# Reworking the kernel's opening: warm-up matmuls, load order, gain broadcast, rope-angle preparation and the first index projection schedule

A Trainium2 kernel in Tile, reviewed for correctness before it was run.

## The reference

~~~python
import jax, jax.numpy as jnp
from jax import lax
import numpy as np
D_MODEL = 1024
BATCH = 1
SEQ = 512
DEPTH = 2
CHUNK = 64
N_MIXERS = 2
ROPE_THETA = 500000.0
EPS = 1e-6
A_HEADS = 16
A_KV_HEADS = 4
A_HEAD_DIM = 64
A_ROT = A_HEAD_DIM // 4
IDX_HEADS = 8
IDX_DIM = 64
IDX_ROT = IDX_DIM // 4
IDX_TOPK_MAX = 256
IDX_WEIGHT_SCALE = (IDX_HEADS ** -0.5) * (IDX_DIM ** -0.5)
A_QBLK = CHUNK
A_IN = A_HEADS * A_HEAD_DIM + 2 * A_KV_HEADS * A_HEAD_DIM + IDX_HEADS * IDX_DIM + IDX_DIM + IDX_HEADS
B_HEADS = 16
B_NOPE = 64
B_ROPE = 32
B_V = 64
B_Q_LORA = 384
B_KV_LORA = 256
B_QBLK = 128
B_IN = B_Q_LORA + B_KV_LORA + B_ROPE
D_FF = 4 * D_MODEL
N_A = (DEPTH + 1) // 2
N_B = DEPTH // 2
kernel_name = 'chunk_causal_dsa_mla_hybrid'
def rms_norm(x, g):
    xf = x.astype(jnp.float32)
    y = xf * lax.rsqrt(jnp.mean(xf * xf, axis=-1, keepdims=True) + EPS)
    return (y * g.astype(jnp.float32)).astype(x.dtype)
def rope_angles(positions, rot_dim):
    inv = ROPE_THETA ** (-jnp.arange(0, rot_dim, 2, dtype=jnp.float32) / rot_dim)
    ang = positions.astype(jnp.float32)[..., None] * inv
    return jnp.cos(ang), jnp.sin(ang)
def apply_rope(x, cos, sin):
    half = x.shape[-1] // 2
    x1 = x[..., :half].astype(jnp.float32)
    x2 = x[..., half:].astype(jnp.float32)
    c = cos[:, :, None, :]
    s = sin[:, :, None, :]
    return jnp.concatenate([x1 * c - x2 * s, x2 * c + x1 * s], axis=-1).astype(x.dtype)
def partial_rope(x, cos, sin, rot):
    return jnp.concatenate([apply_rope(x[..., :rot], cos, sin), x[..., rot:]], axis=-1)
def dsa_mixer(h, w_in, w_out, cos_a, sin_a, cos_i, sin_i):
    bsz, seq, _ = h.shape
    f32 = jnp.float32
    n_q = A_HEADS * A_HEAD_DIM
    n_kv = A_KV_HEADS * A_HEAD_DIM
    n_qi = IDX_HEADS * IDX_DIM
    cuts = [n_q, n_q + n_kv, n_q + 2 * n_kv, n_q + 2 * n_kv + n_qi, n_q + 2 * n_kv + n_qi + IDX_DIM]
    proj = h @ w_in
    q, k, v, qi, ki, wi = jnp.split(proj, cuts, axis=-1)
    q = partial_rope(q.reshape(bsz, seq, A_HEADS, A_HEAD_DIM), cos_a, sin_a, A_ROT)
    k = partial_rope(k.reshape(bsz, seq, A_KV_HEADS, A_HEAD_DIM), cos_a, sin_a, A_ROT)
    v = v.reshape(bsz, seq, A_KV_HEADS, A_HEAD_DIM)
    qi = partial_rope(qi.reshape(bsz, seq, IDX_HEADS, IDX_DIM), cos_i, sin_i, IDX_ROT)
    ki = partial_rope(ki[:, :, None, :], cos_i, sin_i, IDX_ROT)[:, :, 0, :]
    wi = wi.astype(f32) * IDX_WEIGHT_SCALE
    top_k = min(IDX_TOPK_MAX, seq // 4)
    group = A_HEADS // A_KV_HEADS
    scale = A_HEAD_DIM ** -0.5
    key_pos = jnp.arange(seq)
    def block(i):
        start = i * A_QBLK
        qb = lax.dynamic_slice_in_dim(q, start, A_QBLK, axis=1)
        qib = lax.dynamic_slice_in_dim(qi, start, A_QBLK, axis=1)
        wib = lax.dynamic_slice_in_dim(wi, start, A_QBLK, axis=1)
        q_pos = start + jnp.arange(A_QBLK)
        chunk_end = (q_pos // CHUNK + 1) * CHUNK
        logits = jnp.einsum('bthd,bsd->bths', qib, ki, preferred_element_type=f32)
        score = jnp.einsum('bths,bth->bts', jax.nn.relu(logits), wib)
        visible = key_pos[None, :] < chunk_end[:, None]
        score = jnp.where(visible[None], score, -jnp.inf)
        _, sel = lax.top_k(score, top_k)
        sel_ok = sel < chunk_end[None, :, None]
        flat = sel.reshape(bsz, A_QBLK * top_k)[:, :, None, None]
        kg = jnp.take_along_axis(k, flat, axis=1).reshape(bsz, A_QBLK, top_k, A_KV_HEADS, A_HEAD_DIM)
        vg = jnp.take_along_axis(v, flat, axis=1).reshape(bsz, A_QBLK, top_k, A_KV_HEADS, A_HEAD_DIM)
        qg = qb.reshape(bsz, A_QBLK, A_KV_HEADS, group, A_HEAD_DIM)
        s = jnp.einsum('btgrd,btkgd->btgrk', qg, kg, preferred_element_type=f32) * scale
        s = jnp.where(sel_ok[:, :, None, None, :], s, -jnp.inf)
        p = jax.nn.softmax(s, axis=-1)
        o = jnp.einsum('btgrk,btkgd->btgrd', p.astype(vg.dtype), vg, preferred_element_type=f32)
        return o.reshape(bsz, A_QBLK, A_HEADS * A_HEAD_DIM).astype(h.dtype)
    o = lax.map(block, jnp.arange(seq // A_QBLK))
    o = jnp.moveaxis(o, 0, 1).reshape(bsz, seq, A_HEADS * A_HEAD_DIM)
    return o @ w_out
def mla_mixer(h, w_in, q_norm, kv_norm, w_q_up, w_kv_up, w_out, cos_b, sin_b):
    bsz, seq, _ = h.shape
    f32 = jnp.float32
    proj = h @ w_in
    cq, ckv, kr = jnp.split(proj, [B_Q_LORA, B_Q_LORA + B_KV_LORA], axis=-1)
    cq = rms_norm(cq, q_norm)
    ckv = rms_norm(ckv, kv_norm)
    qf = (cq @ w_q_up).reshape(bsz, seq, B_HEADS, B_NOPE + B_ROPE)
    q_nope, q_rope = qf[..., :B_NOPE], apply_rope(qf[..., B_NOPE:], cos_b, sin_b)
    kr = apply_rope(kr[:, :, None, :], cos_b, sin_b)[:, :, 0, :]
    kv = (ckv @ w_kv_up).reshape(bsz, seq, B_HEADS, B_NOPE + B_V)
    k_nope, v = kv[..., :B_NOPE], kv[..., B_NOPE:]
    scale = (B_NOPE + B_ROPE) ** -0.5
    key_pos = jnp.arange(seq)
    def block(i):
        start = i * B_QBLK
        qn = lax.dynamic_slice_in_dim(q_nope, start, B_QBLK, axis=1)
        qr = lax.dynamic_slice_in_dim(q_rope, start, B_QBLK, axis=1)
        s = (jnp.einsum('bthd,bshd->bhts', qn, k_nope, preferred_element_type=f32)
             + jnp.einsum('bthd,bsd->bhts', qr, kr, preferred_element_type=f32)) * scale
        q_pos = start + jnp.arange(B_QBLK)
        chunk_end = (q_pos // CHUNK + 1) * CHUNK
        mask = key_pos[None, :] < chunk_end[:, None]
        s = jnp.where(mask[None, None], s, -jnp.inf)
        p = jax.nn.softmax(s, axis=-1)
        o = jnp.einsum('bhts,bshd->bthd', p.astype(v.dtype), v, preferred_element_type=f32)
        return o.reshape(bsz, B_QBLK, B_HEADS * B_V).astype(h.dtype)
    o = lax.map(block, jnp.arange(seq // B_QBLK))
    o = jnp.moveaxis(o, 0, 1).reshape(bsz, seq, B_HEADS * B_V)
    return o @ w_out
def squared_relu_mlp(h, w_up, w_down):
    a = jax.nn.relu(h @ w_up)
    return (a * a) @ w_down
def setup_inputs(seed: int = 0) -> dict:
    key = jax.random.key(seed)
    ks = jax.random.split(key, 20)
    f32 = jnp.float32
    def nrm(k, shape, fan_in):
        return jax.random.normal(k, shape, f32) * (fan_in ** -0.5)
    def gain(k, shape):
        return 1.0 + 0.02 * jax.random.normal(k, shape, f32)
    x = jax.random.normal(ks[0], (BATCH, SEQ, D_MODEL), f32)
    starts = jax.random.randint(ks[1], (BATCH, 1), 0, 64, dtype=jnp.int32) * CHUNK
    positions = (starts + jnp.arange(SEQ, dtype=jnp.int32)[None, :]).astype(jnp.int32)
    return {
        'x': x,
        'positions': positions,
        'attn_norm': gain(ks[2], (DEPTH, D_MODEL)),
        'mlp_norm': gain(ks[3], (DEPTH, D_MODEL)),
        'a_w_in': nrm(ks[4], (N_A, D_MODEL, A_IN), D_MODEL),
        'a_w_out': nrm(ks[5], (N_A, A_HEADS * A_HEAD_DIM, D_MODEL), A_HEADS * A_HEAD_DIM),
        'b_w_in': nrm(ks[6], (N_B, D_MODEL, B_IN), D_MODEL),
        'b_q_norm': gain(ks[7], (N_B, B_Q_LORA)),
        'b_kv_norm': gain(ks[8], (N_B, B_KV_LORA)),
        'b_w_q_up': nrm(ks[9], (N_B, B_Q_LORA, B_HEADS * (B_NOPE + B_ROPE)), B_Q_LORA),
        'b_w_kv_up': nrm(ks[10], (N_B, B_KV_LORA, B_HEADS * (B_NOPE + B_V)), B_KV_LORA),
        'b_w_out': nrm(ks[11], (N_B, B_HEADS * B_V, D_MODEL), B_HEADS * B_V),
        'mlp_w_up': nrm(ks[12], (DEPTH, D_MODEL, D_FF), D_MODEL),
        'mlp_w_down': nrm(ks[13], (DEPTH, D_FF, D_MODEL), D_FF),
        'final_norm': gain(ks[14], (D_MODEL,)),
    }
def reference(x, positions, attn_norm, mlp_norm, a_w_in, a_w_out, b_w_in, b_q_norm, b_kv_norm,
              b_w_q_up, b_w_kv_up, b_w_out, mlp_w_up, mlp_w_down, final_norm):
    cos_a, sin_a = rope_angles(positions, A_ROT)
    cos_i, sin_i = rope_angles(positions, IDX_ROT)
    cos_b, sin_b = rope_angles(positions, B_ROPE)
    for i in range(DEPTH):
        h = rms_norm(x, attn_norm[i])
        j = i // N_MIXERS
        if i % N_MIXERS == 0:
            x = x + dsa_mixer(h, a_w_in[j], a_w_out[j], cos_a, sin_a, cos_i, sin_i)
        else:
            x = x + mla_mixer(h, b_w_in[j], b_q_norm[j], b_kv_norm[j], b_w_q_up[j],
                              b_w_kv_up[j], b_w_out[j], cos_b, sin_b)
        h = rms_norm(x, mlp_norm[i])
        x = x + squared_relu_mlp(h, mlp_w_up[i], mlp_w_down[i])
    return rms_norm(x, final_norm)
_drawn_inputs = setup_inputs
def setup_inputs(seed=0):
    import zlib
    import numpy as np
    out = dict(_drawn_inputs(seed))
    spreads = {}
    factors = {'b_q_norm': 8.0, 'b_kv_norm': 8.0, 'final_norm': 2.852}
    for name, (base, spread) in spreads.items():
        noise = np.random.default_rng([zlib.crc32(name.encode()), seed]).standard_normal(out[name].shape)
        drawn = base * np.exp(spread * noise) if base else spread * noise
        out[name] = __import__('jax').numpy.asarray(drawn.astype(out[name].dtype))
    for name, factor in factors.items():
        out[name] = (out[name] * factor).astype(out[name].dtype)
    return out
~~~

## The kernel before

This version passed the check below.

Parts that the change does not touch are left out, as marked.

~~~python
import math
from contextlib import ExitStack
import numpy as np
import concourse.bass as bass
import concourse.tile as tile
from concourse import mybir
from concourse._compat import with_exitstack
from concourse.masks import make_identity
F32 = mybir.dt.float32
F32R = mybir.dt.float32r
I32 = mybir.dt.int32
AF = mybir.ActivationFunctionType
OP = mybir.AluOpType
PSUM = bass.MemoryType.PSUM
P = 128
D = 1024
S = 512
NT = S // P
KD = D // P
CHUNK = 64
EPS = 1e-6
THETA = 500000.0
A_HEADS = 16
A_KV = 4
HD = 64
A_ROT = 16
IDX_HEADS = 8
IDX_SCALE = (IDX_HEADS ** -0.5) * (64 ** -0.5)
TOPK = 128
QI0, KI0, WI0 = 1536, 2048, 2112
B_HEADS = 16
B_NOPE = 64
B_ROPE = 32
B_QL = 384
B_KVL = 256
B_IN = B_QL + B_KVL + B_ROPE
DFF = 4096
NEG = -1.0e30
FILL = -1.5 * 2.0 ** 127
TAKEN = -1.75 * 2.0 ** 127
RAWS = 3
WBUFS = 5
class Weights:
    def __init__(self, nc, raws, parts, ones):
        self.nc, self.raws, self.parts, self.ones = nc, raws, parts, ones
        self.items, self.raw, self.done = [], [], []
        self.taken = 0
    def add(self, src, a, n, engs="ap", heads=None):
        self.items.append((src, a, n, engs, heads))
    def quarters(self, w, n):
# ... lines 51 to 54 left out
        def load():
            for i in range(4):
                t = self.quads.tile([P, k * n], F32, name="quad", tag="quad", bufs=4)
# ... lines 58 to 66 left out
        for fn, early in ((load, True), (made(1, (0, 1, 0), (1, 3, 1)), False), (made(1, (1, 3, 0)), False),
                          (made(1, (1, 2, 1)), False), (made(0), False), (made(2), False), (made(3), False)):
            self.items.append((fn, k, n, "ap", early))
    def ahead(self, n):
        while len(self.done) < min(self.taken + n, len(self.items)):
            self.convert()
    def rows(self, w, c0, c1, nk, engs="ap"):
        n = c1 - c0
        per = 1024 // n
# ... lines 76 to 78 left out
    def fetch(self):
        i = len(self.raw)
        if i < len(self.items):
# ... lines 82 to 85 left out
            raw = self.raws.tile([P, a * n], F32, name=f"w{i}_raw", tag="raw")
            self.nc.sync.dma_start(raw.rearrange("p (a n) -> p a n", a=a), src)
            self.raw.append(raw)
    def convert(self):
# ... lines 90 to 101 left out
        hi = self.parts.tile([P, a * n], F32R, name=f"w{i}_hi", tag="whi")
        lo = self.parts.tile([P, a * n], F32R, name=f"w{i}_lo", tag="wlo")
# ... lines 104 to 110 left out
        for v, h, l in views:
# ... lines 112 to 119 left out
            if callable(src):
                for c in range(0, a * n, 512):
                    cs = slice(c, c + 512)
                    nc.gpsimd.tensor_sub(l[:, cs], v[:, cs], h[:, cs].bitcast(F32))
            else:
                (nc.gpsimd if engs[1] == "p" else nc.vector).tensor_sub(l, v, h.bitcast(F32))
        r = lambda t: t.rearrange("p (a n) -> p a n", a=a)
        self.done.append((r(hi), r(lo)))
        while len(self.raw) < min(len(self.done) + RAWS, len(self.items)):
            self.fetch()
    def take(self, count=1, held=0):
        out = []
        for n in range(count):
# ... lines 133 to 136 left out
        while len(self.done) < min(self.taken + WBUFS - count - held, len(self.items)):
            self.convert()
        return out
class Plan:
    def __init__(self):
        self.steps = {}
        self.fill = []
    def at(self, step, rank, fn):
        self.steps.setdefault(step, []).append((rank, len(self.steps[step]) if step in self.steps else 0, fn))
    def filler(self, step, rate, gen):
        self.fill.append((step, rate, gen))
# ... lines 148 to 150 left out
    def run(self):
        first, last = min(self.steps), max(self.steps)
        credit = 0.0
        for s in range(first, last + 1):
            self.step(s)
            if self.fill and self.fill[0][0] <= s:
                credit = min(credit + self.fill[0][1], 1.9)
            while credit >= 1.0 and self.fill and self.fill[0][0] <= s:
                if next(self.fill[0][2], "end") == "end":
                    self.fill.pop(0)
                else:
                    credit -= 1.0
        for _, _, gen in self.fill:
# ... lines 164 to 167 left out
def trunk(ctx: ExitStack, tc: tile.TileContext, x, positions, attn_norm, mlp_norm, a_w_in, a_w_out,
# ... lines 169 to 171 left out
    const = ctx.enter_context(tc.tile_pool(name="const", bufs=1))
    raws = ctx.enter_context(tc.tile_pool(name="raws", bufs=RAWS))
    parts = ctx.enter_context(tc.tile_pool(name="parts", bufs=WBUFS))
    psum = ctx.enter_context(tc.tile_pool(name="psum", bufs=1, space=PSUM))
    def bank(name, i):
        return psum.tile([P, 512], F32, name=name, tag=f"bank{i}")
    class Banks:
        def __init__(self, *ids):
            self.ids, self.n = ids, 0
        def __call__(self, name):
            self.n += 1
            return bank(name, self.ids[(self.n - 1) % len(self.ids)])
    def mm3(ps, lh, ll, rh, rl, first, last):
        nc.tensor.matmul(ps, lh, rh, start=first, stop=False)
        nc.tensor.matmul(ps, lh, rl, start=False, stop=False)
        nc.tensor.matmul(ps, ll, rh, start=False, stop=last)
    smask = const.tile([P, 512], F32, name="smask")
    nc.vector.memset(smask[:, 0:P], 0.0)
    nc.vector.memset(smask[:, P:512], 0.0)
    with tc.high_priority(400):
        rest = bank("rest", 7)
        for _ in range(7):
            nc.tensor.matmul(rest[:, 0:P], smask[:, 0:P], smask[:, 0:P], start=True, stop=True)
    ones = const.tile([P, 1], F32, name="ones")
    nc.vector.memset(ones, 1.0)
    neghalf = const.tile([P, 1], F32, name="neghalf")
    nc.vector.memset(neghalf, -0.5)
    lead = const.tile([P, 72], F32, name="lead")
    nc.gpsimd.memset(lead, 0.0)
    nc.gpsimd.memset(lead[:, 64:65], -3.25)
    table = const.tile([P, 2], F32, name="table")
    nc.scalar.activation(table[:, 0:1], ones, AF.Sin)
    W = Weights(nc, raws, parts, ones)
    W.rows(a_w_in[0][0:P], 1536, 1828, 1)
    W.rows(a_w_in[0][P:3 * P], 1536, 1828, 2)
    W.rows(a_w_in[0][3 * P:6 * P], 1536, 1828, 3, "av")
    W.rows(a_w_in[0][6 * P:8 * P], 1536, 1828, 2)
    W.rows(a_w_in[0], 1828, 2120, KD)
    W.rows(a_w_in[0], 1024, 1536, KD)
    W.rows(a_w_in[0], 0, 512, KD)
    W.rows(a_w_in[0], 512, 1024, KD)
    W.rows(a_w_out[0], 0, D, KD)
    FB = 512
    NB = DFF // FB
    def mlp_weights(i):
        def up(b):
            for c in range(FB // 256):
                c0 = b * FB + c * 256
                W.rows(mlp_w_up[i], c0, c0 + 256, KD)
        def down(b):
            W.rows(mlp_w_down[i][b * FB:(b + 1) * FB, :], 0, D, FB // P)
        up(0)
        for b in range(1, NB):
# ... lines 225 to 227 left out
    def group_weights(g):
        engs = ("av", "ap", "pp", "pp")[g]
        W.rows(b_w_q_up[0], g * 384, (g + 1) * 384, 3, engs)
        W.add(b_w_kv_up[0][:, g * 512:(g + 1) * 512].rearrange("(k p) c -> p k c", p=P), 2, 512, engs, 4)
    def quarter_weights(q):
        W.rows(b_w_out[0][q * 256:(q + 1) * 256, :], 0, D, 2, "pp")
    mlp_weights(0)
    W.rows(b_w_in[0], 0, 336, KD, "av")
    W.rows(b_w_in[0], 336, B_IN, KD, "av")
    for g in range(3):
        group_weights(g)
# ... lines 239 to 243 left out
    ht = ctx.enter_context(tc.tile_pool(name="ht", bufs=1, reuse_waits="tile"))
    pad = ctx.enter_context(tc.tile_pool(name="pad", bufs=1))
    tail = pad.tile([P, 40], F32, name="tail")
    nc.gpsimd.memset(tail, 0.0)
    def gain(pool, row, n, tag="gain"):
        g = pool.tile([P, n], F32, name="gain", tag=tag)
        nc.sync.dma_start(g, bass.AP(tensor=row.tensor, offset=row.offset, ap=[[0, P], [1, n]]))
        return g
    xt = [const.tile([P, D], F32, name=f"x{t}") for t in range(NT)]
    g_row = ht.tile([1, D], F32, name="g_row", tag="h", bufs=2)
    nc.scalar.dma_start(g_row, attn_norm[0:1])
    for t in (1, 2, 3, 0):
        for c in range(2 if t == 1 else 1):
            cs = slice(c * 512, (c + 1) * 512) if t == 1 else slice(0, D)
            nc.sync.dma_start(xt[t][:, cs], x[0, t * P:(t + 1) * P, cs])
        W.fetch()
        if t == 1:
            W.fetch()
    posi = ht.tile([NT, P], I32, name="posi", tag="gain")
    nc.sync.dma_start(posi, positions.rearrange("o (t p) -> (o t) p", p=P))
    one_row = const.tile([1, P], F32, name="one_row")
    nc.vector.memset(one_row, 1.0)
    g_first = [bank("g_ps", c) for c in range(2)]
    for c in range(2):
        nc.tensor.matmul(g_first[c], one_row, g_row[:, c * 512:(c + 1) * 512], start=True, stop=True)
    ident = const.tile([P, P], F32, name="ident")
    make_identity(nc, ident)
    nc.gpsimd.memset(smask[0:CHUNK, 512 - CHUNK:512], NEG)
    ropeC, ropeS = {}, {}
    def rope_tables():
        with tc.tile_pool(name="trig", bufs=1) as tp:
            nf = {"a": A_ROT // 2, "b": B_ROPE // 2}
            n = nf["a"] + nf["b"]
            inv = tp.tile([P, n], F32, name="inv")
            j = 0
            for key, rot in (("a", A_ROT), ("b", B_ROPE)):
                e = -np.arange(0, rot, 2, dtype=np.float32) / np.float32(rot)
                for v in np.power(np.float32(THETA), e):
                    nc.gpsimd.memset(inv[:, j:j + 1], float(v))
                    j += 1
            posf = tp.tile([NT, P], F32, name="posf")
            nc.vector.tensor_copy(posf, posi)
            ps = bank("pos_ps", 4)
            nc.tensor.transpose(ps[:, :NT], posf, ident[:NT, :NT])
            pos = tp.tile([P, NT], F32, name="pos")
            nc.vector.tensor_copy(pos, ps[:, :NT])
            ang = tp.tile([P, 2, NT, n], F32, name="ang")
            for t in range(NT):
                nc.vector.tensor_scalar(ang[:, 0, t, :], inv, pos[:, t:t + 1], None, op0=OP.mult)
            c1 = 6.28125
            c2 = float(np.float32(round((2 * math.pi - c1) * 2 ** 22) / 2 ** 22))
            c3 = float(np.float32(2 * math.pi - c1 - c2))
            big = float(1.5 * 2 ** 23)
            k = tp.tile([P, 2, NT, n], F32, name="turns")
            nc.vector.tensor_scalar(k[:, 0], ang[:, 0], float(1 / (2 * math.pi)), None, op0=OP.mult)
            nc.vector.tensor_scalar(k[:, 1], k[:, 0], 0.25, None, op0=OP.add)
            nc.vector.tensor_scalar(k, k, big, None, op0=OP.add)
            nc.vector.tensor_scalar(k, k, -big, None, op0=OP.add)
            nc.vector.tensor_copy(ang[:, 1], ang[:, 0])
            for c in (c1, c2, c3):
                nc.vector.scalar_tensor_tensor(ang, k, -c, ang, op0=OP.mult, op1=OP.add)
            nc.vector.tensor_scalar(ang[:, 1], ang[:, 1], float(math.pi / 2), None, op0=OP.add)
            lim = float(np.float32(3.1415925))
            nc.vector.tensor_scalar(ang, ang, -lim, lim, op0=OP.max, op1=OP.min)
            sc = tp.tile([P, 2, NT, n], F32, name="sincos")
            nc.scalar.activation(sc, ang, AF.Sin)
            j = 0
            for key in ("a", "b"):
                h = nf[key]
                C = const.tile([P, NT, 2 * h], F32, name="ropeC_" + key)
                Sn = const.tile([P, NT, 2 * h], F32, name="ropeS_" + key)
                nc.vector.tensor_copy(C[:, :, 0:h], sc[:, 1, :, j:j + h])
                nc.vector.tensor_copy(C[:, :, h:2 * h], sc[:, 1, :, j:j + h])
                nc.vector.tensor_scalar(Sn[:, :, 0:h], sc[:, 0, :, j:j + h], -1.0, None, op0=OP.mult)
                nc.vector.tensor_copy(Sn[:, :, h:2 * h], sc[:, 0, :, j:j + h])
                ropeC[key], ropeS[key] = C, Sn
                j += h
    def rope(eng, pool, key, t, base, heads, stride):
        C, Sn = ropeC[key], ropeS[key]
        w = C.shape[2]
        h = w // 2
        p0 = list(base.ap[0])
        straight = bass.AP(tensor=base.tensor, offset=base.offset, ap=[p0, [stride, heads], [1, w]])
        swapped = bass.AP(tensor=base.tensor, offset=base.offset + h,
                          ap=[p0, [stride, heads], [-h, 2], [1, h]])
        c = C[:, t, :][:, None, :].to_broadcast([P, heads, w])
        s = Sn[:, t, :][:, None, :].to_broadcast([P, heads, w])
        u = pool.tile([P, heads, w], F32, name="rope_u", tag="rope", bufs=4)
        v = pool.tile([P, heads, w], F32, name="rope_v", tag="rope", bufs=4)
        eng.tensor_tensor(v.rearrange("p a (b c) -> p a b c", b=2), swapped,
                          s.rearrange("p a (b c) -> p a b c", b=2), op=OP.mult)
        eng.tensor_tensor(u, straight, c, op=OP.mult)
        eng.tensor_add(straight, u, v)
    def rope_out(pool, key, t, dst, ps, first, heads, stride, free):
        C, Sn = ropeC[key], ropeS[key]
        w = C.shape[2]
        h = w // 2
        base = ps[:, first:first + w]
        p0 = list(base.ap[0])
        straight = bass.AP(tensor=base.tensor, offset=base.offset, ap=[p0, [stride, heads], [1, w]])
        swapped = bass.AP(tensor=base.tensor, offset=base.offset + h, ap=[p0, [stride, heads], [-h, 2], [1, h]])
        to = dst[:, first:first + w]
        to = bass.AP(tensor=to.tensor, offset=to.offset, ap=[list(to.ap[0]), [stride, heads], [1, w]])
        c = C[:, t, :][:, None, :].to_broadcast([P, heads, w])
        s = Sn[:, t, :][:, None, :].to_broadcast([P, heads, w])
        v = ps[:, free:free + heads * w].rearrange("p (a b) -> p a b", a=heads)
        u = pool.tile([P, heads, w], F32, name="rope_u", tag="rope", bufs=4)
        nc.vector.tensor_tensor(v.rearrange("p a (b c) -> p a b c", b=2), swapped,
                                s.rearrange("p a (b c) -> p a b c", b=2), op=OP.mult)
        nc.vector.tensor_tensor(u, straight, c, op=OP.mult)
        return nc.vector.tensor_add(to, v, u)
    def rms(pool, dst, src, g, n):
        ss = pool.tile([P, 1], F32, name="rs_s", tag="rs", bufs=8)
        nc.scalar.activation(dst, src, AF.Square, accum_out=ss)
        y = pool.tile([P, 1], F32, name="rs_y", tag="rs", bufs=8)
        nc.vector.tensor_scalar(y, ss, 1.0 / n, EPS, op0=OP.mult, op1=OP.add)
        nc.gpsimd.tensor_tensor(y, y, neghalf, op=OP.pow)
        for c in range(0, n, 512):
            cs = slice(c, min(c + 512, n))
            nc.vector.scalar_tensor_tensor(dst[:, cs], src[:, cs], y, g[:, cs], op0=OP.mult, op1=OP.mult)
    half_sums = []
    def rms_half(dst, src, g, c, done=None):
        cs = slice(c * 512, (c + 1) * 512)
        if c == 0:
            half_sums.append(ht.tile([P, 2], F32, name="rs_s", tag="rs2", bufs=3))
        ss = half_sums[-1]
        nc.scalar.activation(dst[:, cs], src[:, cs], AF.Square, scale=D ** -0.5, accum_out=ss[:, c:c + 1])
        if c == 1:
            half_sums.pop()
            y = ht.tile([P, 1], F32, name="rs_y", tag="rs", bufs=8)
            nc.vector.tensor_scalar(y, ss[:, 0:1], ss[:, 1:2], EPS, op0=OP.add, op1=OP.add)
            nc.gpsimd.tensor_tensor(y, y, neghalf, op=OP.pow)
            for i in range(2):
                cs = slice(i * 512, (i + 1) * 512)
                nc.vector.scalar_tensor_tensor(dst[:, cs], src[:, cs], y, g[:, cs], op0=OP.mult, op1=OP.mult)
                if done is not None:
                    done(cs)
    def to_feature_major(src, nk, hi, lo, t, banks):
        for k0 in range(0, nk, 4):
            n = min(4, nk - k0)
            ps = banks("tps")
            for k in range(n):
                nc.tensor.transpose(ps[:, k * P:(k + 1) * P], src[:, (k0 + k) * P:(k0 + k + 1) * P], ident)
            pv = ps[:, :n * P].rearrange("p (k t) -> p k t", k=n)
            h = hi[:, k0:k0 + n, t * P:(t + 1) * P]
# ... lines 389 to 391 left out
    class Norm:
        def __init__(self, row, g=None, lag=1):
            self.lag = lag
            self.g = gain(ht, row, D) if g is None else g
            self.hi = ht.tile([P, KD, S], F32R, name="hT_hi", tag="hT_hi")
            self.lo = ht.tile([P, KD, S], F32R, name="hT_lo", tag="hT_lo")
            self.h, self.y = {}, {}
            self.banks = Banks(2, 3)
        def gains(self, t):
            h = self.h[t] = ht.tile([P, D], F32, name="h", tag="h", bufs=2)
            for c in range(2):
                cs = slice(c * 512, (c + 1) * 512)
                nc.vector.tensor_mul(h[:, cs], xt[t][:, cs], self.g[c])
        def factor(self, pool, t):
            junk = pool.tile([P, D], mybir.dt.bfloat16, name="junk", tag="junk", bufs=1)
            ss, y = lead[:, 2 * t:2 * t + 1], lead[:, 2 * t + 1:2 * t + 2]
            self.y[t] = y
            nc.scalar.activation(junk, xt[t], AF.Square, accum_out=ss)
            nc.vector.tensor_scalar(y, ss, 1.0 / D, EPS, op0=OP.mult, op1=OP.add)
            nc.gpsimd.tensor_tensor(y, y, neghalf, op=OP.pow)
        def scale(self, t):
            h = self.h[t] = ht.tile([P, D], F32, name="h", tag="h", bufs=2)
            rms(ht, h, xt[t], self.g, D)
        def turn(self, t):
            with tc.high_priority(60):
                to_feature_major(self.h.pop(t), KD, self.hi, self.lo, t, self.banks)
        def follow(self, t, c):
            if c == 0:
                return
            if self.lag == 2 and t >= 2:
                self.turn(t - 2)
# ... lines 423 to 431 left out
    def run(gen):
        for _ in gen:
            pass
    def out_proj(oh, ol, banks, after=None, held=0):
        n = oh.shape[1]
        ws = W.take(n, held)
        for t in range(NT):
            for c in range(2):
                cs = slice(c * 512, (c + 1) * 512)
                ps = banks("wo_ps")
                for j in range(n):
                    wh, wl = ws[j]
                    mm3(ps, oh[:, j, t * P:(t + 1) * P], ol[:, j, t * P:(t + 1) * P], wh[:, 0, cs], wl[:, 0, cs],
                        j == 0, j == n - 1)
                    if j % 2 == 1 and j < n - 1:
                        yield
                nc.vector.tensor_add(xt[t][:, cs], ps, xt[t][:, cs])
                if after is not None:
                    after(t, c)
                yield
    PTW = 3 * 384 + 4 * P
    def plan_heads(plan, pool, scale, masks, passes, vv, groups, wide=0, free=0):
        S_B, T_B, T_B3 = Banks(0, 1), Banks(2, 3), Banks(2, 3, 7)
        O = {}
        rings = []
        p_ring = [ht.tile([P, 2, 512], F32, name="p", tag="h", bufs=2) for _ in range(2)]
        rb_ring = ht.tile([P, 2, 4, 2, 64], F32, name="rb", tag="gain")
        def head(h, b, pair):
            H = {}
            def unit(qb, s):
                N = (qb + 1) * P
                U = {}
                def scores():
# ... lines 465 to 467 left out
                    for i, (l, r) in enumerate(pp):
                        nc.tensor.matmul(ps[:, :N], l[:, qb * P:(qb + 1) * P], r[:, :N],
                                         start=i == 0, stop=i == len(pp) - 1)
                def top():
                    if "sums" not in pair:
                        pair["sums"] = pool.tile([P, 8], F32, name="sums", tag="sums", bufs=3)
                    U["m"] = pool.tile([P, 1], F32, name="m", tag="m", bufs=4)
                    U["p"] = p_ring[qb // 2][:, qb % 2]
                    nc.vector.tensor_tensor_reduce(out=U["p"][:, :N], in0=U["ps"][:, :N], in1=masks(qb), scale=-scale,
                                                   scalar=3.0e38, op0=OP.add, op1=OP.min, accum_out=U["m"])
                def expo():
                    c = 4 * (h % 2) + qb
# ... lines 480 to 488 left out
                def part_hi():
                    if not rings:
                        rings.extend(ht.tile([P, 2, PTW], F32R, name=n, tag=t)
# ... lines 492 to 521 left out
            def merge_copy():
                if j == 0:
                    pair["o"] = pool.tile([P, S], F32, name="o", tag="o", bufs=2)
# ... lines 525 to 532 left out
        def pair_end(hp, b, pair):
            q = next(i for i in range(len(groups)) if sum(groups[:i + 1]) > hp)
            k = hp - sum(groups[:q])
            def spread():
                r = pool.tile([P, 8], F32, name="rsum", tag="sums", bufs=3)
# ... lines 538 to 541 left out
            def turn():
                pair["R"] = bank("R", 6)
                for qb in range(NT):
                    nc.tensor.transpose(pair["R"][:, qb * P:(qb + 1) * P],
                                        pair["rb"][:, qb].rearrange("p j d -> p (j d)"), ident)
            def norm():
                nc.vector.tensor_mul(pair["o"], pair["o"], pair["R"])
            def part_hi():
                if k == 0:
                    O[q] = tuple(pool.tile([P, groups[q], S], F32R, name=n, tag=f"{n}{groups[q]}",
                                           bufs=min(2, groups.count(groups[q]))) for n in ("oh", "ol"))
                nc.gpsimd.tensor_tensor(O[q][0][:, k], pair["o"], ones.to_broadcast([P, S]), op=OP.mult)
            def part_lo():
                nc.gpsimd.tensor_sub(O[q][1][:, k], pair["o"], O[q][0][:, k].bitcast(F32))
            def norm_half(j):
                if j == 0:
                    pair["o"] = pool.tile([P, S], F32, name="o", tag="o", bufs=2)
                    nc.scalar.copy(pair["o"], pair["R"])
                rows = slice(64 * j, 64 * j + 64)
                nc.vector.tensor_mul(pair["o"][rows], pair["po"][j][rows], pair["o"][rows])
            if hp < wide:
                plan.at(b + 10, 7, spread)
# ... lines 564 to 566 left out
                end = b + 15
            else:
                plan.at(b + 11, 7, spread)
                plan.at(b + 16, 2, turn)
# ... lines 571 to 574 left out
        for hp in range(8):
# ... lines 576 to 578 left out
            pair_end(hp, 8 * hp, pair)
        return O
    def mixer_a():
        with ExitStack() as sa:
            att = sa.enter_context(tc.tile_pool(name="attA", bufs=1, reuse_waits="tile"))
            vva = att.tile([P, NT, A_KV * 128 + 64], F32R, name="vva")
            knat = att.tile([P, NT, A_KV, HD], F32, name="knat")
            qnat = [att.tile([P, NT, 512], F32, name=f"qnat{i}") for i in range(2)]
            bias = {qb: att.tile([P, (qb + 1) * P], F32, name=f"bias{qb}") for qb in range(1, NT)}
            with ExitStack() as sp:
                pr = sp.enter_context(tc.tile_pool(name="projA", bufs=1, reuse_waits="tile"))
                nm = Norm(None, g_first)
                hi, lo = nm.hi, nm.lo
                inat = [pr.tile([P, 584], F32, name=f"inat{t}") for t in range(NT)]
                f_b, g_b = Banks(4, 5, 6, 7), Banks(0, 1, 2, 3)
                ips = {t: bank("ip", 4 + t) for t in range(1, NT)}
                def out_of(dst, ps, t):
                    nc.scalar.activation(dst, ps, AF.Copy, scale=nm.y[t])
                def idx_rows(t, k0, ws):
                    wh, wl = ws
                    for i in range(wh.shape[1]):
                        k = k0 + i
                        mm3(ips[t][:, :292], hi[:, k, t * P:(t + 1) * P], lo[:, k, t * P:(t + 1) * P],
                            wh[:, i, :], wl[:, i, :], k == 0, k == KD - 1)
                def idx_tile(t, ws):
                    a0, a1 = (1828, 2120) if t else (KI0, KI0 + 64)
                    ps = g_b("ip")
                    run(proj_rows(hi, lo, t, ws, a1 - a0, ps, a0 - 1828))
                    out_of(inat[t][:, a0 - QI0:a1 - QI0], ps[:, :a1 - a0], t)
                with tc.manual_schedule(engines={mybir.EngineType.PE, mybir.EngineType.Activation,
                                                 mybir.EngineType.DVE}):
                    nm.gains(1)
                    w0, w1 = W.take(1, 4)[0], W.take(1, 4)[0]
                    nm.turn(1)
                    idx_rows(1, 0, w0)
                    idx_rows(1, 1, w1)
                    nm.gains(2)
                    nm.turn(2)
                    w2 = W.take(1, 4)[0]
                    idx_rows(2, 0, w0)
                    idx_rows(2, 1, w1)
                    nm.factor(pr, 1)
                    idx_rows(1, 3, w2)
                    nm.gains(3)
                    nm.turn(3)
                    idx_rows(2, 3, w2)
                    w3 = W.take(1, 4)[0]
                    nm.factor(pr, 2)
                    idx_rows(3, 0, w0)
                    idx_rows(3, 1, w1)
                    idx_rows(3, 3, w2)
                    nm.gains(0)
                    nm.turn(0)
                    nm.factor(pr, 3)
                    idx_rows(1, 6, w3)
                    out_of(inat[1][:, :292], ips[1][:, :292], 1)
                    W.ahead(1)
                    idx_rows(2, 6, w3)
                    out_of(inat[2][:, :292], ips[2][:, :292], 2)
                    W.ahead(2)
                    nm.factor(pr, 0)
                    idx_rows(3, 6, w3)
                    out_of(inat[3][:, :292], ips[3][:, :292], 3)
                rope_tables()
                def proj_tiles(banks, done):
                    ps = [banks("pp") for _ in range(NT)]
                    for c in range(4):
                        wh, wl = W.take()[0]
                        for t in range(NT):
                            for i in range(2):
# ... lines 649 to 654 left out
                def kv_done(t, ps):
                    out_of(knat[:, t].rearrange("p g d -> p (g d)"), ps[:, 0:256], t)
                    v = pr.tile([P, A_KV, 64], F32, name="v", tag="v", bufs=2)
                    out_of(v, ps[:, 256:512].rearrange("p (g d) -> p g d", g=A_KV), t)
                    w = vva[:, t, 0:64]
                    vh, vl = (bass.AP(tensor=w.tensor, offset=w.offset + o, ap=[list(w.ap[0]), [128, A_KV], [1, 64]])
                              for o in (64, 128))
                    nc.scalar.copy(vh, v)
                    nc.gpsimd.tensor_sub(vl, v, vh.bitcast(F32))
                    nc.gpsimd.tensor_sub(vva[:, t, 0:64], v[:, 0], vva[:, t, 64:128].bitcast(F32))
                    rope(nc.gpsimd, att, "a", t, knat[:, t, 0, 0:16], A_KV, HD)
                def q_done(i, t, ps):
                    out_of(qnat[i][:, t, :], ps, t)
                    rope(nc.gpsimd, att, "a", t, qnat[i][:, t, 0:16], 8, HD)
                with tc.manual_schedule(engines={mybir.EngineType.PE}):
                    ws = W.take(3)
                    for t in (1, 2, 3, 0):
                        idx_tile(t, ws)
                        if t == 0:
                            rope(nc.vector, att, "a", t, inat[t][:, 512:528], 1, HD)
                        else:
                            rope(nc.vector, att, "a", t, inat[t][:, 0:16], 9, HD)
                            nc.vector.tensor_scalar(inat[t][:, 576:584], inat[t][:, 576:584], IDX_SCALE, None, op0=OP.mult)
                    side = proj_tiles(f_b, kv_done)
                    for _ in range(6):
                        next(side)
                    T_B, S_B = Banks(2, 3), Banks(0, 1)
                    qis, qps = [], {}
                    def q_turn(hp):
                        ps = T_B("qip")
                        for t in range(1, NT):
                            nc.tensor.transpose(ps[:, t * P:(t + 1) * P], inat[t][:, hp * P:(hp + 1) * P], ident)
                        return ps
                    qps[0] = q_turn(0)
                    next(side)
                    ki1 = pr.tile([P, S], F32R, name="ki1")
                    ki2 = pr.tile([P, S], F32R, name="ki2")
                    ps = bank("kip", 1)
                    for t in range(NT):
                        nc.tensor.transpose(ps[:64, t * P:(t + 1) * P], inat[t][:, 512:576], ident)
                    nc.scalar.copy(ki1[0:64], ps[0:64])
                    nc.scalar.copy(ki1[64:128], ps[0:64])
# ... lines 697 to 699 left out
                    def rounds(qb):
                        for _ in range(TOPK // 8):
                            m8 = att.tile([P, 8], F32, name="m8", tag="m8", bufs=6)
# ... lines 703 to 705 left out
                            yield
                        nc.scalar.activation(acc[qb], acc[qb], AF.Relu, bias=lead[:, 64:65], scale=-2.0 ** -126)
                        nc.scalar.activation(acc[qb], acc[qb], AF.Copy, bias=-2.0 ** 100, scale=2.0 ** 102)
                    def turns():
                        yield from tops[0]
                        for _ in range(TOPK // 8):
# ... lines 712 to 721 left out
                    def score(qb, h):
                        N = (qb + 1) * P
# ... lines 724 to 732 left out
                        r = acc[qb] if h == 0 else pr.tile([P, 512], F32, name="relu", tag="relu", bufs=4)[:, :N]
# ... lines 734 to 745 left out
                    for h in range(IDX_HEADS):
                        if h % 2 == 0:
                            ps = qps.pop(h // 2) if h // 2 in qps else q_turn(h // 2)
                        q = pr.tile([P, S - P], F32R, name="qis", tag="qis", bufs=8)
# ... lines 750 to 767 left out
            at = sa.enter_context(tc.tile_pool(name="attA2", bufs=1, reuse_waits="tile"))
            plan = Plan()
            K, Q = {}, {}
            def plan_keys(g):
                E = {}
# ... lines 773 to 776 left out
                def part():
                    k1 = at.tile([P, S], F32R, name="k1", tag="k1", bufs=2)
                    k2 = at.tile([P, S], F32R, name="k2", tag="k2", bufs=2)
# ... lines 780 to 788 left out
            def plan_queries(hp):
                E = {}
# ... lines 791 to 795 left out
                def part(j):
                    src = E["ps"][64 * j:64 * j + 64]
                    q = at.tile([P, S], F32R, name="qs", tag="qs", bufs=4)
# ... lines 799 to 812 left out
            O = plan_heads(plan, at, HD ** -0.5, masks, passes, lambda h, kb: vva[:, kb, h // 4 * 128:][:, 0:192], (4, 2, 2), 2, 4)
# ... lines 814 to 831 left out
    def mixer_b(nm):
        with ExitStack() as sa:
            at = sa.enter_context(tc.tile_pool(name="attB", bufs=1, reuse_waits="tile"))
            cq_hi = at.tile([P, 3, S], F32R, name="cq_hi")
            cq_lo = at.tile([P, 3, S], F32R, name="cq_lo")
            ck_hi = at.tile([P, 2, S], F32R, name="ck_hi")
            ck_lo = at.tile([P, 2, S], F32R, name="ck_lo")
            NK = 3
            kh = [at.tile([96, S], F32R, name=f"kh{i}") for i in range(NK)]
            kl = [at.tile([96, S], F32R, name=f"kl{i}") for i in range(NK)]
            V, QN = {}, {}
            def values(g, t, w, banks):
                if t == 0:
                    V[g] = at.tile([P, NT, 4, P], F32R, name="vv", tag="vv", bufs=2)
# ... lines 846 to 853 left out
            def queries(g, t, ws, banks):
                if t == 0:
                    QN[g] = at.tile([P, NT, 384], F32, name="qn", tag="qn", bufs=2)
# ... lines 857 to 863 left out
            with ExitStack() as sp:
                pr = sp.enter_context(tc.tile_pool(name="projB", bufs=1, reuse_waits="tile"))
                gb = pr.tile([P, B_QL + B_KVL], F32, name="g_b")
# ... lines 867 to 869 left out
                nats = [pr.tile([P, B_IN], F32, name=f"nat{t}") for t in range(NT)]
# ... lines 871 to 888 left out
                for t in range(NT):
                    part(t, ws, 1)
                    nat = nats[t]
                    sq = sqs[t] = pr.tile([P, B_IN], F32, name="sq", tag="sq", bufs=2)
# ... lines 893 to 904 left out
            a2 = sa.enter_context(tc.tile_pool(name="attB2", bufs=1, reuse_waits="tile"))
            plan = Plan()
            WK, Q = {0: WK0}, {}
# ... lines 908 to 917 left out
            def plan_keys(hp):
                E = {}
# ... lines 920 to 936 left out
            def plan_queries(h, s):
                E = {}
# ... lines 939 to 943 left out
                def part():
                    qh = a2.tile([96, S], F32R, name="qh", tag="qh", bufs=2)
                    ql = a2.tile([96, S], F32R, name="ql", tag="ql", bufs=2)
# ... lines 947 to 960 left out
            O = plan_heads(plan, a2, (B_NOPE + B_ROPE) ** -0.5, masks, passes,
# ... lines 962 to 977 left out
    def mlp(i, nm, follower):
        with ExitStack() as sm:
            mp = sm.enter_context(tc.tile_pool(name=f"mlp{i}", bufs=1, reuse_waits="tile"))
# ... lines 981 to 991 left out
            def up(b):
                u = mp.tile([P, 4, S], F32, name="u", tag="u", bufs=2)
# ... lines 994 to 1011 left out
            def part(v):
                lh = mp.tile([P, 2, S // 2], F32R, name="lh", tag="lh", bufs=8)
                ll = mp.tile([P, 2, S // 2], F32R, name="ll", tag="ll", bufs=8)
# ... lines 1015 to 1069 left out
    class Final:
        def __init__(self):
            self.g = gain(ht, final_norm, D)
        def follow(self, t, c):
            if c == 0:
                self.o = ht.tile([P, D], F32, name="fo", tag="h", bufs=2)
# ... lines 1076 to 1081 left out
_INS = ['x', 'positions', 'attn_norm', 'mlp_norm', 'a_w_in', 'a_w_out', 'b_w_in', 'b_q_norm', 'b_kv_norm',
        'b_w_q_up', 'b_w_kv_up', 'b_w_out', 'mlp_w_up', 'mlp_w_down', 'final_norm']
_OUTS = [((1, S, D), 'float32')]
def kernel(**inputs):
# ... lines 1086 to 1089 left out
    for name in _INS:
        a = np.ascontiguousarray(inputs[name])
        arrays[f"in_{name}_dram"] = a
        args.append(nc.dram_tensor(f"in_{name}_dram", a.shape, mybir.dt.from_np(a.dtype), kind="ExternalInput").ap())
    for i, (shape, dtype) in enumerate(_OUTS):
        args.append(nc.dram_tensor(f"out_{i}_dram", shape, mybir.dt.from_np(np.dtype(dtype)),
# ... lines 1096 to 1101 left out
~~~

## The change

The change shortens the start of the kernel. PE is warmed on a block of `xt[0]` set to ones, SP issues the opening loads in a fixed order with `positions` early, and the attention gain is broadcast by a full 128-row matmul against a one-hot matrix. Token positions are transposed inside the hand-ordered region of mixer A so that the rope tables can start sooner, with their angle arithmetic held in a PSUM bank. The squares, factors and weight conversions are spread out so that ACT and DVE stay off PE's critical path.

~~~diff
--- before.py
+++ after.py
@@ -184,15 +184,8 @@
     def mm3(ps, lh, ll, rh, rl, first, last):
         nc.tensor.matmul(ps, lh, rh, start=first, stop=False)
         nc.tensor.matmul(ps, lh, rl, start=False, stop=False)
         nc.tensor.matmul(ps, ll, rh, start=False, stop=last)
-    smask = const.tile([P, 512], F32, name="smask")
-    nc.vector.memset(smask[:, 0:P], 0.0)
-    nc.vector.memset(smask[:, P:512], 0.0)
-    with tc.high_priority(400):
-        rest = bank("rest", 7)
-        for _ in range(7):
-            nc.tensor.matmul(rest[:, 0:P], smask[:, 0:P], smask[:, 0:P], start=True, stop=True)
     ones = const.tile([P, 1], F32, name="ones")
     nc.vector.memset(ones, 1.0)
     neghalf = const.tile([P, 1], F32, name="neghalf")
     nc.vector.memset(neghalf, -0.5)
@@ -202,11 +195,11 @@
     table = const.tile([P, 2], F32, name="table")
     nc.scalar.activation(table[:, 0:1], ones, AF.Sin)
     W = Weights(nc, raws, parts, ones)
     W.rows(a_w_in[0][0:P], 1536, 1828, 1)
-    W.rows(a_w_in[0][P:3 * P], 1536, 1828, 2)
-    W.rows(a_w_in[0][3 * P:6 * P], 1536, 1828, 3, "av")
-    W.rows(a_w_in[0][6 * P:8 * P], 1536, 1828, 2)
+    W.rows(a_w_in[0][P:3 * P], 1536, 1828, 2, "av")
+    W.rows(a_w_in[0][3 * P:6 * P], 1536, 1828, 3, "ap")
+    W.rows(a_w_in[0][6 * P:8 * P], 1536, 1828, 2, "ap")
     W.rows(a_w_in[0], 1828, 2120, KD)
     W.rows(a_w_in[0], 1024, 1536, KD)
     W.rows(a_w_in[0], 0, 512, KD)
     W.rows(a_w_in[0], 512, 1024, KD)
@@ -249,28 +242,45 @@
         g = pool.tile([P, n], F32, name="gain", tag=tag)
         nc.sync.dma_start(g, bass.AP(tensor=row.tensor, offset=row.offset, ap=[[0, P], [1, n]]))
         return g
     xt = [const.tile([P, D], F32, name=f"x{t}") for t in range(NT)]
-    g_row = ht.tile([1, D], F32, name="g_row", tag="h", bufs=2)
-    nc.scalar.dma_start(g_row, attn_norm[0:1])
-    for t in (1, 2, 3, 0):
-        for c in range(2 if t == 1 else 1):
-            cs = slice(c * 512, (c + 1) * 512) if t == 1 else slice(0, D)
-            nc.sync.dma_start(xt[t][:, cs], x[0, t * P:(t + 1) * P, cs])
-        W.fetch()
-        if t == 1:
+    nc.vector.memset(xt[0][:, 0:P], 1.0)
+    rest = bank("rest", 7)
+    for _ in range(14):
+        nc.tensor.matmul(rest[:, 0:P], xt[0][:, 0:P], xt[0][:, 0:P], start=True, stop=True)
+    g_row = ht.tile([P, D], F32, name="g_row", tag="h", bufs=2)
+    first = const.tile([P, P], F32, name="first")
+    nc.vector.memset(g_row, 0.0)
+    nc.vector.memset(first, 0.0)
+    nc.vector.memset(first[0:1], 1.0)
+    nc.scalar.dma_start(g_row[0:1], attn_norm[0:1])
+    posi = ht.tile([NT, P], I32, name="posi", tag="gain")
+    with tc.manual_schedule(engines={mybir.EngineType.SP}):
+        for t in (1, 2, 3, 0):
+            for c in range(2 if t == 1 else 1):
+                cs = slice(c * 512, (c + 1) * 512) if t == 1 else slice(0, D)
+                nc.sync.dma_start(xt[t][:, cs], x[0, t * P:(t + 1) * P, cs])
             W.fetch()
-    posi = ht.tile([NT, P], I32, name="posi", tag="gain")
-    nc.sync.dma_start(posi, positions.rearrange("o (t p) -> (o t) p", p=P))
-    one_row = const.tile([1, P], F32, name="one_row")
-    nc.vector.memset(one_row, 1.0)
+            if t == 1:
+                W.fetch()
+            if t == 2:
+                nc.sync.dma_start(posi, positions.rearrange("o (t p) -> (o t) p", p=P))
     g_first = [bank("g_ps", c) for c in range(2)]
     for c in range(2):
-        nc.tensor.matmul(g_first[c], one_row, g_row[:, c * 512:(c + 1) * 512], start=True, stop=True)
+        nc.tensor.matmul(g_first[c], first, g_row[:, c * 512:(c + 1) * 512], start=True, stop=True)
     ident = const.tile([P, P], F32, name="ident")
     make_identity(nc, ident)
+    smask = const.tile([P, 512], F32, name="smask")
+    nc.gpsimd.memset(smask, 0.0)
     nc.gpsimd.memset(smask[0:CHUNK, 512 - CHUNK:512], NEG)
     ropeC, ropeS = {}, {}
+    pos = const.tile([P, NT], F32, name="pos")
+    def token_positions(tp):
+        posf = tp.tile([NT, P], F32, name="posf")
+        nc.vector.tensor_copy(posf, posi)
+        ps = bank("pos_ps", 3)
+        nc.tensor.transpose(ps[:, :NT], posf, ident[:NT, :NT])
+        return ps
     def rope_tables():
         with tc.tile_pool(name="trig", bufs=1) as tp:
             nf = {"a": A_ROT // 2, "b": B_ROPE // 2}
             n = nf["a"] + nf["b"]
@@ -280,26 +290,21 @@
                 e = -np.arange(0, rot, 2, dtype=np.float32) / np.float32(rot)
                 for v in np.power(np.float32(THETA), e):
                     nc.gpsimd.memset(inv[:, j:j + 1], float(v))
                     j += 1
-            posf = tp.tile([NT, P], F32, name="posf")
-            nc.vector.tensor_copy(posf, posi)
-            ps = bank("pos_ps", 4)
-            nc.tensor.transpose(ps[:, :NT], posf, ident[:NT, :NT])
-            pos = tp.tile([P, NT], F32, name="pos")
-            nc.vector.tensor_copy(pos, ps[:, :NT])
-            ang = tp.tile([P, 2, NT, n], F32, name="ang")
+            both = bank("ang", 0)
+            ang, turns = (both[:, o:o + 2 * NT * n].rearrange("p (a t n) -> p a t n", a=2, t=NT) for o in (0, 256))
             for t in range(NT):
                 nc.vector.tensor_scalar(ang[:, 0, t, :], inv, pos[:, t:t + 1], None, op0=OP.mult)
             c1 = 6.28125
             c2 = float(np.float32(round((2 * math.pi - c1) * 2 ** 22) / 2 ** 22))
             c3 = float(np.float32(2 * math.pi - c1 - c2))
             big = float(1.5 * 2 ** 23)
             k = tp.tile([P, 2, NT, n], F32, name="turns")
-            nc.vector.tensor_scalar(k[:, 0], ang[:, 0], float(1 / (2 * math.pi)), None, op0=OP.mult)
-            nc.vector.tensor_scalar(k[:, 1], k[:, 0], 0.25, None, op0=OP.add)
-            nc.vector.tensor_scalar(k, k, big, None, op0=OP.add)
-            nc.vector.tensor_scalar(k, k, -big, None, op0=OP.add)
+            nc.vector.tensor_scalar(turns[:, 0], ang[:, 0], float(1 / (2 * math.pi)), None, op0=OP.mult)
+            nc.vector.tensor_scalar(turns[:, 1], turns[:, 0], 0.25, None, op0=OP.add)
+            nc.vector.tensor_scalar(turns, turns, big, None, op0=OP.add)
+            nc.vector.tensor_scalar(k, turns, -big, None, op0=OP.add)
             nc.vector.tensor_copy(ang[:, 1], ang[:, 0])
             for c in (c1, c2, c3):
                 nc.vector.scalar_tensor_tensor(ang, k, -c, ang, op0=OP.mult, op1=OP.add)
             nc.vector.tensor_scalar(ang[:, 1], ang[:, 1], float(math.pi / 2), None, op0=OP.add)
@@ -401,14 +406,15 @@
             h = self.h[t] = ht.tile([P, D], F32, name="h", tag="h", bufs=2)
             for c in range(2):
                 cs = slice(c * 512, (c + 1) * 512)
                 nc.vector.tensor_mul(h[:, cs], xt[t][:, cs], self.g[c])
-        def factor(self, pool, t):
+        def squares(self, pool, t):
             junk = pool.tile([P, D], mybir.dt.bfloat16, name="junk", tag="junk", bufs=1)
+            nc.scalar.activation(junk, xt[t], AF.Square, accum_out=lead[:, 2 * t:2 * t + 1])
+        def factor(self, t):
             ss, y = lead[:, 2 * t:2 * t + 1], lead[:, 2 * t + 1:2 * t + 2]
             self.y[t] = y
-            nc.scalar.activation(junk, xt[t], AF.Square, accum_out=ss)
-            nc.vector.tensor_scalar(y, ss, 1.0 / D, EPS, op0=OP.mult, op1=OP.add)
+            self.factored = nc.vector.tensor_scalar(y, ss, 1.0 / D, EPS, op0=OP.mult, op1=OP.add)
             nc.gpsimd.tensor_tensor(y, y, neghalf, op=OP.pow)
         def scale(self, t):
             h = self.h[t] = ht.tile([P, D], F32, name="h", tag="h", bufs=2)
             rms(ht, h, xt[t], self.g, D)
@@ -611,36 +617,44 @@
                     w0, w1 = W.take(1, 4)[0], W.take(1, 4)[0]
                     nm.turn(1)
                     idx_rows(1, 0, w0)
                     idx_rows(1, 1, w1)
+                    w2 = W.take(1, 4)[0]
                     nm.gains(2)
                     nm.turn(2)
-                    w2 = W.take(1, 4)[0]
                     idx_rows(2, 0, w0)
                     idx_rows(2, 1, w1)
-                    nm.factor(pr, 1)
+                    ps = token_positions(pr)
+                    w3 = W.take(1, 4)[0]
+                    nm.gains(3)
                     idx_rows(1, 3, w2)
-                    nm.gains(3)
                     nm.turn(3)
+                    nc.vector.tensor_copy(pos, ps[:, :NT])
+                    nm.squares(pr, 1)
                     idx_rows(2, 3, w2)
-                    w3 = W.take(1, 4)[0]
-                    nm.factor(pr, 2)
                     idx_rows(3, 0, w0)
                     idx_rows(3, 1, w1)
                     idx_rows(3, 3, w2)
                     nm.gains(0)
+                    idx_rows(1, 6, w3)
                     nm.turn(0)
-                    nm.factor(pr, 3)
-                    idx_rows(1, 6, w3)
+                    nm.squares(pr, 2)
+                    W.ahead(1)
+                    nm.squares(pr, 3)
+                    W.ahead(2)
+                    nm.factor(1)
                     out_of(inat[1][:, :292], ips[1][:, :292], 1)
-                    W.ahead(1)
+                    nm.squares(pr, 0)
+                    W.ahead(3)
                     idx_rows(2, 6, w3)
-                    out_of(inat[2][:, :292], ips[2][:, :292], 2)
-                    W.ahead(2)
-                    nm.factor(pr, 0)
+                    nm.factor(2)
                     idx_rows(3, 6, w3)
-                    out_of(inat[3][:, :292], ips[3][:, :292], 3)
-                rope_tables()
+                    nm.factor(3)
+                with tc.issue_after(nm.factored.ins):
+                    rope_tables()
+                for t in (2, 3):
+                    out_of(inat[t][:, :292], ips[t][:, :292], t)
+                nm.factor(0)
                 def proj_tiles(banks, done):
                     ps = [banks("pp") for _ in range(NT)]
                     for c in range(4):
                         wh, wl = W.take()[0]
~~~

## The check

The check is the build for the chip, then a run in the instruction-level simulator with its race detector on. The run must end, and the outputs must be finite and agree with the reference within bounds. The ways it can end:

A. it passes
B. a data race: two accesses to the same memory (SBUF, PSUM or DRAM) that nothing orders, a PSUM bank conflict among them
C. a semaphore race: a wait that different increments can meet, or an increment or clear that is not ordered with a wait and can change what the wait sees
D. deadlock or hang: instructions wait on each other for ever, whether the build finds the cycle, the simulator stops, or the run times out
E. NaN or inf turns up in an output or on the way
F. wrong values: finite, but they differ from the reference by more than the check allows
G. a read of memory that was never written or still holds another tile's data, or an access out of bounds
H. the build refuses the kernel: no space, an operand or instruction that the hardware rules do not allow, or a check of the builder such as low-precision accumulation
I. the chip stops the program with an error

## The review, before the run

**Opening loads (SP, now in fixed order).** The order is x1a, x1b, w0, w1, x2, w2, posi, x3, w3, x0, w4. `raws` has 3 slots, so w3 waits for conversion 0 and w4 for conversion 1. Conversion 0 runs on ACT and Pool, conversion 1 on ACT and DVE. Neither needs x0, which is queued behind w3. `gains(3)` needs x3, which is ahead of w3. No cycle.

**Warm-up.** `nc.vector.memset(xt[0][:, 0:P], 1.0)` precedes 14 matmuls, and the x0 DMA then overwrites the block. All are tracked accesses to one tile. `rest` leaves bank 7 before `ips[3]` first writes it.

**Gain broadcast.** `g_row` is zeroed in full before row 0 is loaded, and `first` has ones only in row 0. The K=128 product is therefore the gain, with no unwritten reads. Tag `h` has 2 slots: g_row, h1, h2 (after the gain matmuls), h3 (after turn 1), h0 (after turn 2). That holds.

**Converted weights.** There are 5 slots. Items 0–3 are held and `ahead(1)` takes the fifth. `ahead(2)` and `ahead(3)` reuse those of w0 and w1, whose last readers `idx_rows(3, 0, w0)` and `idx_rows(3, 1, w1)` are already earlier on PE. Safe.

**Angles in PSUM.** `both` uses columns 0–191 and 256–447 of bank 0. `scalar_tensor_tensor(ang, k, -c, ang, ...)` has one PSUM input, because `k` is in SBUF. The bank is free once all four `gains` are done. `idx_tile(1)` takes it afterwards. Safe.

**Factors.** `squares` precedes `factor` for every t. `out_of` for tiles 2 and 3 follows their factors. `issue_after(nm.factored.ins)` names factor 3, which is traced earlier. Safe.

**Bank 3, the place that deserves the least trust.** `token_positions` moves the position transpose from bank 4 to `bank("pos_ps", 3)`. `Norm.banks` is `Banks(2, 3)`, and each `turn` makes two calls (`nk` = 8, in steps of 4). Every turn therefore uses bank 2 and then bank 3. Each bank tag has one slot.

The traced order is:
1. `turn(2)` uses banks 2 and 3.
2. `ps = token_positions(pr)` writes bank 3.
3. `nm.gains(3)`, `idx_rows(1, 3, w2)`.
4. `nm.turn(3)` uses bank 2, then bank 3.
5. `nc.vector.tensor_copy(pos, ps[:, :NT])` is the only read of the position tile.

Bank 3 is released only when that copy has run. The second half of `turn(3)` cannot make its first write to bank 3 before then.

The region is `manual_schedule` over PE, Activation and DVE, so DVE follows code order. `to_feature_major` splits each bank into hi and lo. Its last lines are not shown, but lo needs a two-tensor subtract from PSUM. The Trainium skill's PSUM page says GpSimd cannot touch PSUM, so the subtract is on DVE.

The cycle is then:
- PE's transposes of k = 4..7 for tile 3 wait for the release of `pos_ps`.
- The release waits for the DVE copy into `pos`.
- The copy stands behind DVE's lo subtract for those same transposes.
- That subtract waits for PE.

`high_priority(60)` in `turn` does not move the copy ahead. A bank outside 2 and 3 (bank 4 is idle here), or the copy placed before `turn(3)`, would break the cycle. In the old code the positions used bank 4 and their copy lay outside this region.

Passing would require `manual_schedule` to be only a preference, so that DVE could hoist the copy. The name and the careful hand ordering argue against that. The wait is built from slot releases, so the build should find it before any simulation.

**Space.** `first`, `pos` and `posf` add about 1 KiB per partition, while the trig pool loses `ang`, `posf` and `pos`. Small risk.

**Numerics.** Same formulas in fp32. Low risk.

A 0.12, B 0.01, C 0.01, D 0.78, E 0.01, F 0.02, G 0.02, H 0.03, I 0.00

Forecast: D

## The result

The version deadlocked.

~~~text
DeadlockException: Deadlock detected!
Tile w7_raw_328 (needed by I-329, InstDMACopy from kernel.py::87) is waiting for a slot of tag 'raw' of pool 'raws' (bufs=3); all of that tag's slots are held by w4_raw_127, w5_raw_205, w6_raw_241.
Tile tps_262 (needed by I-263, InstMatmult from kernel.py::391) is waiting for a slot of tag 'bank3' of pool 'psum' (bufs=1); all of that tag's slots are held by pos_ps_235.
If the tiles on a line above must be live at the same time, raise bufs= for their tag or give some of them another tag.
  line 1111, in kernel: with tile.TileContext(nc, schedule_with_timeline_sim=True) as tc:
~~~

## The repair

A later version passed the same check. Against the failing version:

~~~diff
--- before.py
+++ after.py
@@ -271,33 +271,33 @@
     make_identity(nc, ident)
     smask = const.tile([P, 512], F32, name="smask")
     nc.gpsimd.memset(smask, 0.0)
     nc.gpsimd.memset(smask[0:CHUNK, 512 - CHUNK:512], NEG)
     ropeC, ropeS = {}, {}
     pos = const.tile([P, NT], F32, name="pos")
     def token_positions(tp):
         posf = tp.tile([NT, P], F32, name="posf")
         nc.vector.tensor_copy(posf, posi)
-        ps = bank("pos_ps", 3)
+        ps = bank("pos_ps", 4)
         nc.tensor.transpose(ps[:, :NT], posf, ident[:NT, :NT])
         return ps
     def rope_tables():
         with tc.tile_pool(name="trig", bufs=1) as tp:
             nf = {"a": A_ROT // 2, "b": B_ROPE // 2}
             n = nf["a"] + nf["b"]
             inv = tp.tile([P, n], F32, name="inv")
             j = 0
             for key, rot in (("a", A_ROT), ("b", B_ROPE)):
                 e = -np.arange(0, rot, 2, dtype=np.float32) / np.float32(rot)
                 for v in np.power(np.float32(THETA), e):
                     nc.gpsimd.memset(inv[:, j:j + 1], float(v))
                     j += 1
-            both = bank("ang", 0)
+            both = bank("ang", 4)
             ang, turns = (both[:, o:o + 2 * NT * n].rearrange("p (a t n) -> p a t n", a=2, t=NT) for o in (0, 256))
             for t in range(NT):
                 nc.vector.tensor_scalar(ang[:, 0, t, :], inv, pos[:, t:t + 1], None, op0=OP.mult)
             c1 = 6.28125
             c2 = float(np.float32(round((2 * math.pi - c1) * 2 ** 22) / 2 ** 22))
             c3 = float(np.float32(2 * math.pi - c1 - c2))
             big = float(1.5 * 2 ** 23)
             k = tp.tile([P, 2, NT, n], F32, name="turns")
             nc.vector.tensor_scalar(turns[:, 0], ang[:, 0], float(1 / (2 * math.pi)), None, op0=OP.mult)
~~~

## Which parts matter

Each of these was run through the same check:

- only the part of the repair at lines 280 to 280 (from `ps = bank("pos_ps", 3)`) of the failing version: passed the check
- only the part of the repair at lines 294 to 294 (from `both = bank("ang", 0)`) of the failing version: deadlocked, as before

## Why

**Code order.** All of this lies inside the region that is `manual_schedule` over PE, Activation and DVE:

1. `nm.turn(2)`
2. `idx_rows(2, 0, w0)`, `idx_rows(2, 1, w1)`
3. `ps = token_positions(pr)`, which transposes the positions into `bank("pos_ps", 3)`
4. the take of `w3`, `nm.gains(3)`, `idx_rows(1, 3, w2)`
5. `nm.turn(3)`
6. `nc.vector.tensor_copy(pos, ps[:, :NT])`

The holder `pos_ps` is first written at step 3. Its only reader is step 6.

**The waiter.** `Norm.banks` is `Banks(2, 3)`. Each turn calls it twice, because `nk` is 8 and the loop steps by 4. So every turn takes bank 2 first and bank 3 second. The first `tps` tile for bank 3 after `pos_ps` in code order is therefore the second half of `turn(3)`. It stands after the holder's write and before the holder's only read. Each bank tag has one slot, since the pool has `bufs=1`.

**The cycle.**
- The second half of `turn(3)` on PE waits for the release of `pos_ps`.
- That release waits for the DVE copy into `pos`.
- DVE keeps code order here, and the copy stands behind `turn(3)`'s DVE work on its second half.
- That work waits for PE's transposes.

The tool names the first link: "Tile tps_262 (needed by I-263, InstMatmult from kernel.py::391)" waits for `bank3`, held by `pos_ps_235`. Counted through the diff, line 391 is the `nc.tensor.transpose` in `to_feature_major`. The DVE instruction that stands ahead of the copy is in lines left out, so that link is inferred.

**The `raws` line is a consequence.** After `w3` is taken, four items are converted and seven raw tiles are fetched, `w0` to `w6`. The fetch of `w7` is traced when `w4` is converted, in `W.ahead(1)`, which comes after `turn(3)`. With the region stopped, `w4` is not converted, so `w4`, `w5` and `w6` keep all three slots. Raising `bufs` for `raws`, as the message suggests, would not touch the bank cycle (not run).

**The repair.** `ps = bank("pos_ps", 4)` is the cure. Run alone, it passed. Between the position transpose and its copy, nothing in the region uses bank 4: the turns use 2 and 3, `ips` uses 5, 6 and 7, and the gains use 0 and 1. `turn(3)` then follows `turn(2)` in bank 3, whose readers all come earlier in code order. The circular wait is gone, not hidden.

`both = bank("ang", 4)` has nothing to do with the fault. Run alone, it deadlocked as before, and the first line passes with the angles still in bank 0. Why it was moved is not shown.

Placing the copy before `nm.turn(3)` should also break the cycle (not run).

**Not settled.** The evidence does not show whether ACT stops on `turn(3)` itself or on a later instruction. It also does not show what part `high_priority(60)` plays.

## On a chip

The build stops, so no program reached a chip. If this order were emitted with its waits, it would hang there too, because the Trainium skill's PSUM page says VectorE's queue is strict FIFO, so the copy could not pass the instruction that waits for PE. This rests on that page, the code's order and the inferred DVE link; no run on a chip is shown.

## The review in hindsight

The review was right in both cause and letter. The deciding step was to count the banks of each turn ("Every turn therefore uses bank 2 and then bank 3") and then list the traced order, with the copy into `pos` after `nm.turn(3)`. That set a one-slot tile's only read behind the next writer of the same bank.

It filled the gap left by unseen lines with an argument, that a two-tensor subtract from PSUM must be on DVE. It also said openly what passing would require, namely that `manual_schedule` be only a preference. The build's refusal closes that doubt.

It named bank 4 as a free bank, and the run of that line alone passed. Its clearing of the angles in bank 0 is borne out by the same run.

It did not foresee the `raws` line of the message, which is only a follow-on of the stopped region. No real flaw.

## What to carry to other kernels

When a PSUM tile moves into a hand-ordered region, list every user of its bank between its first write and its last read in code order. With one slot per bank, another writer between the two closes a cycle if the read stands behind that writer's own consumer on the same engine. For rotating helpers such as `Banks(2, 3)`, count the calls to find which bank each one gets. When a deadlock message names several tags, find the one whose holder's release stands behind its waiter; the others may only follow from it.
